# A change to a kernel

A Trainium2 kernel in raw Bass. Each change is traced through the code before it is run; then its result is given, and at the end why.

## The inputs

From the reference program:

~~~python
D_MODEL = 1024
BATCH = 1
SEQ = 256
DEPTH = 2
HEAD_DIM = 64
GROUP_WIDTH = D_MODEL // 2
GROUP_HEADS = GROUP_WIDTH // HEAD_DIM
RW_HEADS = GROUP_HEADS
RW_DIM = GROUP_WIDTH
DECAY_LORA = 64
AAA_LORA = 64
GATE_LORA = 128
RW_GN_EPS = 64e-5
MLA_HEADS = GROUP_HEADS
MLA_NOPE = HEAD_DIM
MLA_ROPE = HEAD_DIM // 2
MLA_V = HEAD_DIM
MLA_Q_RANK = D_MODEL // 4
MLA_KV_RANK = D_MODEL // 8
FOX_HEADS = GROUP_HEADS
FOX_DIM = GROUP_WIDTH
MOBA_HEADS = GROUP_HEADS
MOBA_DIM = GROUP_WIDTH
MOBA_BLOCK = 256
MOBA_TOPK = 3
MOBA_Q_CHUNK = 32
Q_BLOCK = 128
ROPE_THETA = 10000.0
NORM_EPS = 1e-6
D_FF = 256 * ((8 * D_MODEL // 3 + 255) // 256)
N_EXPERTS = 8
TOP_K = 2
D_EXPERT = 7 * D_MODEL // 2
RW_SIZES = (RW_DIM, RW_DIM, RW_DIM, DECAY_LORA, AAA_LORA, GATE_LORA)
RW_COLS = sum(RW_SIZES)
MLA_SIZES = (MLA_Q_RANK, MLA_KV_RANK, MLA_ROPE)
IN0_COLS = RW_COLS + sum(MLA_SIZES)
FOX_SIZES = (FOX_DIM, FOX_DIM, FOX_DIM, FOX_HEADS)
FOX_COLS = sum(FOX_SIZES)
D_MIX = D_MODEL
def setup_inputs(seed=0):
    out = dict(first_inputs(seed))
    for name, value in second_inputs(seed + 1).items():
        if name != "x":
            out[name + "_2"] = value
    return out
def setup_inputs(seed=0):
    import zlib
    import numpy as np
    out = dict(_drawn_inputs(seed))
    spreads = {}
    factors = {'rw_lnx_b_0': 2.743,
     'mla_qnorm_0': 2.702,
     'norm_gain_2': 4.323,
     'conv_b_2': 3.519,
     'gate_a_b_2': 35.868,
     'gate_x_b_2': 26.529}
    for name, (base, spread) in spreads.items():
        noise = np.random.default_rng([zlib.crc32(name.encode()), seed]).standard_normal(out[name].shape)
        drawn = base * np.exp(spread * noise) if base else spread * noise
        out[name] = __import__('jax').numpy.asarray(drawn.astype(out[name].dtype))
    for name, factor in factors.items():
        out[name] = (out[name] * factor).astype(out[name].dtype)
    return out
~~~

## The kernel

This version passes the check below. Parts that the changes do not touch are left out, as marked.

~~~python
from contextlib import ExitStack
import numpy as np
import concourse.bass as bass
from concourse import mybir
F32 = mybir.dt.float32
F32R = mybir.dt.float32r
BF16 = mybir.dt.bfloat16
I32 = mybir.dt.int32
ALU = mybir.AluOpType
ACT = mybir.ActivationFunctionType
AX_X = mybir.AxisListType.X
P = 128
T = 256
TT = T // P
D = 1024
DC = D // P
HD = 64
NH = 8
GW = NH * HD
GC = GW // P
E = 8
RING = 3
SLOT = 2048
SLOT_COLS = SLOT // DC
N_IN0, N_OUT, N_FFN, N_IN1 = 9, 4, 33, 12
FFN_STEPS = 11
MOE_STEPS = 14
MOE_SLOTS = 3 * MOE_STEPS
N_EARLY = N_IN0 + N_OUT + N_FFN + N_IN1 + N_OUT
N_MOE = E * MOE_SLOTS
N_IN2 = 14
N_LATE = 2 * (N_IN2 + N_OUT)
W_MOE = N_EARLY
W_LATE = N_EARLY + N_MOE
EPS = 1e-6
GN_EPS = 64e-5
NEG = -1e30
LAG = 3
NL = LAG + 2
LEVELS = (2, 4, 8, 16, 32, 64)
def rope_table(n_rot, theta, period, first=0):
    half = n_rot // 2
    inv = np.float32(theta) ** (-np.arange(0, n_rot, 2, dtype=np.float32) / np.float32(n_rot))
    ang = np.arange(T, dtype=np.float32)[None, :] * inv[:, None].astype(np.float32)
    cos, sin = np.ones((P, T), np.float32), np.zeros((P, T), np.float32)
    for f in range(P):
        if 0 <= f % period - first < n_rot:
            row = (f % period - first) % half
            cos[f], sin[f] = np.cos(ang[row]), np.sin(ang[row])
    return cos, sin
def rope_partner(n_rot, period, first=0):
    perm, half = np.zeros((P, P), np.float32), n_rot // 2
    for o in range(P):
        r = o % period - first
        if 0 <= r < half:
            perm[o + half, o] = -1.0
        elif half <= r < n_rot:
            perm[o - half, o] = 1.0
    return perm
# ... lines 60 to 73 left out
    count = ((gap >= 0) & (gap <= 128)) * 1.0 + ((gap >= 0) & (gap % 4 == 0)) + ((gap >= 0) & (gap % 16 == 0))
# ... lines 75 to 90 left out
PARAMS = dict(
# ... lines 92 to 95 left out
def program(nc, x_dram, const_dram, param_dram, w_dram, out_dram, const_at):
    ctx = ExitStack()
    with ctx:
        def sb(name, cols, dt=F32):
            return ctx.enter_context(nc.sbuf_tensor(name, [P, cols], dt))
        def sem(name):
            return ctx.enter_context(nc.semaphore(name))
        ring = sb("weight_ring", RING * SLOT)
        with nc.sbuf_tensor("rwkv_scratch", [P, 7168], F32) as scratch_b:
            pass
        whi = [sb(f"weights_high{i}", SLOT, F32R) for i in range(2)]
        wlo = [sb(f"weights_low{i}", SLOT, F32R) for i in range(2)]
        uhi_ = sb("operand_high", DC * T, F32R)
        ulo_ = sb("operand_low", DC * T, F32R)
# ... lines 110 to 112 left out
        cst = sb("constants", const_dram.shape[1])
        par = sb("parameters", param_dram.shape[1])
        tiny = sb("tiny", 192)
        zero16 = sb("zero16", P, BF16)
        passes_i = sb("expert_passes", 1, I32)
        ARENA = 15872
        with nc.sbuf_tensor("arena", [P, ARENA], F32) as arena:
            pass
        with ExitStack() as over:
            over.enter_context(nc.sbuf_tensor("arena_start", [P, ARENA - 2 * SLOT - 4 * 512], F32))
            whi.append(over.enter_context(nc.sbuf_tensor("weights_high2", [P, SLOT], F32R)))
            wlo.append(over.enter_context(nc.sbuf_tensor("weights_low2", [P, SLOT], F32R)))
            hhi = [over.enter_context(nc.sbuf_tensor(f"hidden_high{i}", [P, 512], F32R)) for i in range(2)]
            hlo = [over.enter_context(nc.sbuf_tensor(f"hidden_low{i}", [P, 512], F32R)) for i in range(2)]
        uT_ = sq_
        hT = hT_[:, :].rearrange("p (c t) -> p c t", c=DC)
        uT = sq_[:, :].rearrange("p (c t) -> p c t", c=DC)
        uhi = uhi_[:, :].rearrange("p (c t) -> p c t", c=DC)
        ulo = ulo_[:, :].rearrange("p (c t) -> p c t", c=DC)
# ... lines 132 to 135 left out
        def C(name):
            a, n = const_at[name]
            return cst[:, a:a + n]
        par_at, at = {}, 0
        for k, n in PARAMS.items():
            par_at[k] = (at, n)
            at += n
        def Pm(name):
            a, n = par_at[name]
            return par[:, a:a + n]
        def col(name, i):
            a, _ = par_at[name]
            return par[:, a + i:a + i + 1]
        class Arena:
            def __init__(self, start=0):
                self.at = start
            def take(self, n):
                a = self.at
                self.at += n
                assert self.at <= ARENA, self.at
                return arena[:, a:a + n]
        def chunks(ap, c):
            return ap.rearrange("p (c t) -> p c t", c=c)
        banks = [ctx.enter_context(nc.psum_tensor(f"bank{i}", [P, 512], F32)) for i in range(8)]
# ... lines 160 to 167 left out
        names = ("squares_ready", "std_ready", "u_half", "u_ready", "h_ready", "y_ready",
                 "zero_ready",
                 "lora_in", "kk_in", "decay_in", "exp_in", "exp_out", "keys_ready", "bonus_in",
                 "masked", "level_ct", "inv_update", "solve_x", "solve_u", "state_ready", "tok_ready",
                 "gn_in", "gn_sq", "gn_std", "gn_var", "kk_sq", "kk_std", "lru_arg",
                 "mla_sq", "mla_std", "mla_q", "mla_kv", "rope_in", "rope_done",
                 "nmax_ready", "exp_done", "rz_ready", "prob_ready",
                 "fox_z", "fox_e", "fox_d", "stick_z", "stick_l", "stick_n", "stick_arg", "stick_w",
                 "conv_done", "lru_gates", "lru_a", "lru_t", "lru_q", "lru_s", "lam_in", "lam_e", "lam_c",
                 "gate_raw", "gate_done",
                 "router_l", "router_e", "router_sel", "tok_major", "onehot", "onehot_g",
                 "moe_tab", "moe_gu", "moe_sig", "moe_hid", "moe_down", "moe_x", "moe_y", "moe_ytok",
                 "moe_gt", "moe_gtt", "moe_g", "moe_sc", "moe_add", "moe_end",
                 "act_hi", "act_lo", "moe_xh", "moe_h", "moe_tr", "moe_hh", "ffn_mid", "ffn_h", "ffn_hh", "moe_mid", "moe_act", "moe_vec", "ffn_gate", "ffn_gu", "ffn_sig", "ffn_hid", "ffn_down", "out_ready")
        S = {n: sem(n) for n in names}
        class Channel:
            def __init__(self, which, filled, freed):
                self.which, self.filled, self.freed, self.np, self.nc = which, filled, freed, 0, 0
            def claim(self, pe):
                n = self.np
                if n >= len(self.which):
                    pe.wait_ge(self.freed, n - len(self.which) + 1)
                return banks[self.which[n % len(self.which)]]
            def fill(self, ins):
                ins.then_inc(self.filled, 1)
                self.np += 1
                return self.np
            def take(self, eng):
                eng.wait_ge(self.filled, self.nc + 1)
                return banks[self.which[self.nc % len(self.which)]]
            def free(self, ins):
                ins.then_inc(self.freed, 1)
                self.nc += 1
                return self.nc
        A = Channel((0, 1, 6, 7), sem("psum_for_scalar"), sem("scalar_read_psum"))
        V = Channel((2, 3, 4, 5), sem("psum_for_vector"), sem("vector_read_psum"))
        class Step:
            def __init__(self, eng, chain):
                self.eng, self.chain, self.n, self.said = eng, chain, 0, {}
            def own(self, ins):
                self.n += 1
                ins.then_inc(self.chain, 1)
                self.eng.wait_ge(self.chain, self.n)
            def lone(self, ins):
                self.n += 1
                ins.then_inc(self.chain, 1)
            def settle(self):
                self.eng.wait_ge(self.chain, self.n)
            def say(self, ins, name):
                self.said[name] = self.said.get(name, 0) + 1
                ins.then_inc(S[name], 1)
            def wait_said(self, name):
                self.eng.wait_ge(S[name], self.said[name])
# ... lines 221 to 225 left out
        ATT = ar.at
# ... lines 227 to 249 left out
        KR = scratch_b[:, 2048:4096].rearrange("p (c a k t) -> p c a k t", c=GC, a=TT, k=2)
# ... lines 251 to 261 left out
        AT_A = arena[:, 0:14 * T]
# ... lines 263 to 268 left out
        AT = AT0.rearrange("p (h q s) -> p h q s", h=NH, q=4)
# ... lines 270 to 284 left out
        r1a, r1b = att_area[:, 0:2 * T], att_area[:, 2 * T:4 * T]
        am = Arena()
        ttok = am.take(TT * D).rearrange("p (a n) -> p a n", a=TT)
        lg = am.take(TT * E)
        big = am.take(TT * E * E)
        big2 = am.take(TT * E * E)
        rank, selm, ex, comb, posm = [am.take(TT * E) for _ in range(5)]
        cnt = am.take(E)
        table = am.take((2 * E + 1) * 4).rearrange("p (e k) -> p e k", e=2 * E + 1)
        cur = am.take(4)
        m0, den = am.take(TT), am.take(TT)
        mcnt = am.take(2)
        oh = am.take(TT * P).rearrange("p (a s) -> p a s", a=TT)
        ohg = am.take(TT * P).rearrange("p (a s) -> p a s", a=TT)
        ohgT = am.take(T)
        xg = am.take(DC * P).rearrange("p (c s) -> p c s", c=DC)
        ysl = am.take(D)
        sigb = [am.take(2 * T) for _ in range(2)]
        gtmp = [am.take(2 * T) for _ in range(2)]
        hf = [am.take(2 * T) for _ in range(2)]
        assert am.at <= ARENA - 2 * SLOT - 4 * 512
        ah = Arena()
        hq = chunks(ah.take(GC * T), GC)
        hk = chunks(ah.take(GC * T), GC)
        hv = ah.take(TT * GW).rearrange("p (a n) -> p a n", a=TT)
        hq2_ = ah.take(2 * GC * T)
        hq2 = hq2_.rearrange("p (q c t) -> p q c t", q=2, c=GC)
        gsig = chunks(hq2_, DC)
        gate = chunks(ah.take(DC * T), DC)
        bx = chunks(ah.take(2 * T), 2)
# ... lines 315 to 323 left out
        zb, zl, zw = [az.take(4 * 384).rearrange("p (h n) -> p h n", h=4) for _ in range(3)]
        assert max(ah.at, a1.at) <= ARENA - (NL + 4) * 384
        lam_t = tiny[:, 16:80]
        nmx = tiny[:, 80:96].rearrange("p (n k) -> p n k", k=2)
# ... lines 328 to 331 left out
        def slot(i):
            return ring[:, (i % RING) * SLOT:(i % RING + 1) * SLOT]
# ... lines 334 to 375 left out
        def _(pe):
            wn = [0, 0]
            def mm(out, lhsT, rhs, start=True, stop=True):
                return pe.matmul(out, lhsT, rhs, start=start, stop=stop, skip_group_check=True)
            def mm3(out, lhs, rhs, start, stop):
                mm(out, lhs[0], rhs[0], start=start, stop=False)
                mm(out, lhs[0], rhs[1], start=False, stop=False)
                return mm(out, lhs[1], rhs[0], start=False, stop=stop)
            def tr(out, in_):
                return pe.transpose(out, in_, C("ident"))
            def parts(n, bufs, inner):
                return [x[n % bufs][:, :].rearrange("p (c n) -> p c n", c=inner) for x in (whi, wlo)]
            halves = [0, 0]
            def operand_split():
                halves[0] += 2
                halves[1] += 1
                pe.wait_ge(S["act_lo"], halves[1])
            def second_half(c):
                if c == DC // 2 and halves[1] < halves[0]:
                    halves[1] += 1
                    pe.wait_ge(S["act_lo"], halves[1])
            def project(ch, late=0):
                n = wn[late]
                pe.wait_ge(split[late], n + 1)
                h, l = parts(n, 2, DC)
                bank = ch.claim(pe)[:, :].rearrange("p (j t) -> p j t", j=2)
                for j in range(2):
                    cols = slice(j * P, (j + 1) * P)
                    for c in range(DC):
                        second_half(c)
                        last = mm3(bank[:, j, :], (h[:, c, cols], l[:, c, cols]), (uhi[:, c, :], ulo[:, c, :]), c == 0, c == DC - 1)
                consumed[late, n] = (ch.filled, ch.fill(last))
                wn[late] += 1
            def project_tok(ch, late=0):
                n = wn[late]
                pe.wait_ge(split[late], n + 1)
                h, l = parts(n, 2, DC)
                bank = ch.claim(pe)[:, :].rearrange("p (a n) -> p a n", a=TT)
                for a in range(TT):
                    rows = slice(a * P, (a + 1) * P)
                    for c in range(DC):
                        second_half(c)
                        last = mm3(bank[:, a, :], (uhi[:, c, rows], ulo[:, c, rows]), (h[:, c, :], l[:, c, :]), c == 0, c == DC - 1)
                consumed[late, n] = (ch.filled, ch.fill(last))
                wn[late] += 1
            def norm(k):
                bank = A.claim(pe)
                for c in range(DC):
                    if c % 4 == 0:
                        pe.wait_ge(S["squares_ready"], 2 * k + c // 4 + 1)
                    last = mm(bank[:, 0:T], C("ones"), sq[:, c, :], start=(c == 0), stop=(c == DC - 1))
                A.fill(last)
# ... lines 428 to 448 left out
            def head_scores(q2, k):
                def go(h, bank):
                    q = q2[:, h % 2, h // 2, :]
                    mm(bank[:, 0:P], q[:, 0:P], k[:, h // 2, 0:P])
                    return mm(bank[:, P:P + T], q[:, P:T], k[:, h // 2, :])
                return go
            def rope(x, n, which):
                for c in range(0, n, 2):
                    bank = V.claim(pe)
                    V.fill(mm(bank[:, :], C(f"partner_{which}"), x[:, c:c + 2, :]))
# ... lines 459 to 494 left out
            def mla_scores(h, bank):
                mm(bank[:, 0:P], qh[:, h, 0:P], kh[:, h, 0:P])
                return mm(bank[:, P:P + T], qh[:, h, P:T], kh[:, h, :])
# ... lines 498 to 599 left out
            def out_projection(k, late=0):
                operand_split()
                for _ in range(N_OUT):
                    project(V, late)
# ... lines 604 to 624 left out
            def ffn_down(k, ahead, step):
                pe.wait_ge(split[0], ahead + (k + 1))
                h, l = parts(k, 2, 2)
                hh, hl = chunks(hhi[step % 2][:, :], 2), chunks(hlo[step % 2][:, :], 2)
                for f in range(2):
                    for c in range(DC):
                        cols = slice(c * P, (c + 1) * P)
                        last = mm3(banks[4 + c // 2][:, (c % 2) * T:(c % 2 + 1) * T], (h[:, f, cols], l[:, f, cols]),
                                   (hh[:, f, :], hl[:, f, :]), False, False)
                last.then_inc(S["ffn_down"], 1)
# ... lines 635 to 666 left out
            def fox_scores(h, bank):
                q = fq2[:, h % 2, h // 2, :]
                for lo, q0, nk in ((0, 0, P), (P, P, T)):
                    o = bank[:, lo:lo + nk]
                    mm(o, q[:, q0:q0 + P], fk[:, h // 2, 0:nk], stop=False)
                    last = mm(o, pick[:, h:h + 1].broadcast_to([P, P]), fnd[:, 0:nk], start=False)
                return last
# ... lines 674 to 686 left out
            for a in range(TT):
                for c4 in range(2):
# ... lines 689 to 691 left out
                    A.fill(last)
            pe.wait_ge(S["router_sel"], 1)
            bank = V.claim(pe)
            mm(bank[:, 0:E], C("mask4")[:, 0:P], selm[:, 0:E])
# ... lines 696 to 703 left out
            def moe_up(k, ahead, half, g):
                pe.wait_ge(split[0], ahead + (k + 1))
                h, l = parts(k, 3, DC)
                for c in range(DC):
                    last = mm3(banks[half][:, g * T:(g + 1) * T], (xhi[:, c, :], xlo[:, c, :]), (h[:, c, :], l[:, c, :]),
                               c == 0, c == DC - 1)
                if g:
                    last.then_inc(S["moe_gu"], 1)
            def moe_turn(count, half):
                pe.wait_ge(S["moe_h"], count)
                for f in range(2):
                    last = tr(banks[3][:, f * P:(f + 1) * P], hf[half][:, f * P:(f + 1) * P])
                last.then_inc(S["moe_tr"], 1)
            def moe_down(k, ahead, count, half):
                pe.wait_ge(S["moe_hid"], count)
                pe.wait_ge(split[0], ahead + (k + 1))
                h, l = parts(k, 3, 2)
                for f in range(2):
                    rows = slice(f * P, (f + 1) * P)
                    for o in range(2):
                        cols = slice(o * 512, (o + 1) * 512)
                        last = mm3(banks[4 + o][:, :], (hhi[half][:, rows], hlo[half][:, rows]), (h[:, f, cols], l[:, f, cols]),
                                   False, False)
                last.then_inc(S["moe_down"], 1)
            mm(banks[4][:, :], zero16[:, :], zero16[:, 0:1].broadcast_to([P, 512])).then_inc(S["moe_down"], 1)
            def gather(count):
                pe.wait_ge(S["onehot"], count)
                for c4 in range(2):
                    for c in range(4):
                        for a in range(TT):
                            cc = 4 * c4 + c
                            last = mm(banks[6 + c4][:, c * P:(c + 1) * P], ttok[:, a, cc * P:(cc + 1) * P], oh[:, a, :],
                                      start=(a == 0), stop=(a == 1))
                last.then_inc(S["moe_g"], 1)
            def open_outputs():
                for o in range(2):
                    mm(banks[4 + o][:, :], zero16[:, :], zero16[:, 0:1].broadcast_to([P, 512]), stop=False)
            gather(1)
            open_outputs()
            with pe.Fori(0, passes) as ps:
                with pe.Fori(0, E) as e:
                    ex_n = pe.snap(ps * E + e)
                    pe.wait_ge(S["moe_x"], ex_n + 1)
                    slots_n = pe.snap(ex_n * MOE_SLOTS)
                    steps_n = pe.snap(ex_n * MOE_STEPS)
                    k0 = N_EARLY
                    moe_up(k0, slots_n, 0, 0)
                    moe_up(k0 + 1, slots_n, 0, 1)
                    def step(k, slots_, steps_, s):
                        moe_up(k, slots_, (s + 1) % 2, 0)
                        moe_turn(steps_ + (s + 1), s % 2)
                        moe_up(k + 1, slots_, (s + 1) % 2, 1)
                        moe_down(k + 2, slots_, steps_ + (s + 1), s % 2)
                    with pe.Fori(0, (MOE_STEPS - 2) // 2) as it:
                        slots_i = pe.snap(slots_n + it * 6)
                        steps_i = pe.snap(steps_n + it * 2)
                        for s in range(2):
                            step(k0 + 2 + 3 * s, slots_i, steps_i, s)
                    s = MOE_STEPS - 2
                    step(k0 + 2 + 3 * s, slots_n, steps_n, s)
                    moe_turn(steps_n + MOE_STEPS, 1)
                    gather(ex_n + 2)
                    pe.wait_ge(S["onehot_g"], ex_n + 1)
                    for a in range(TT):
                        last = tr(banks[2][:, a * P:(a + 1) * P], ohg[:, a, :])
                    last.then_inc(S["moe_gt"], 1)
                    moe_down(k0 + MOE_SLOTS - 1, slots_n, steps_n + MOE_STEPS, 1)
                    pe.wait_ge(S["moe_ytok"], ex_n + 1)
                    for c2 in range(4):
                        bank = banks[c2]
                        for c in range(2):
                            cc = 2 * c2 + c
                            last = mm(bank[:, c * T:(c + 1) * T], ysl[:, cc * P:(cc + 1) * P], ohgT)
                        last.then_inc(S["moe_sc"], 1)
                    open_outputs()
                    pe.wait_ge(S["moe_add"], ex_n * 4 + 2)
            pe.wait_ge(S["moe_end"], 1)
            norm(4)
            for l in range(2):
                norm(5 + l)
                operand_split()
                for kind in ("q", "q", "k", "k", "v", "v", "g", "g", "x", "g", "q", "k", "v", "g"):
                    if kind == "v":
                        project_tok(A, 1)
                    else:
# ... lines 789 to 822 left out
        def _(act):
            st = Step(act, sem("scalar_step"))
            def a_(out, in_, f, **kw):
                return act.activation(out, in_, f, **kw)
            def evac(dst, width=512):
                bank = A.take(act)
                A.free(a_(dst, bank[:, 0:width], ACT.Copy))
            def hi(n, late=0):
                lands = late_landed if late else landed
                act.wait_ge(lands[n % RING], 16 * (n // RING + 1))
                if n >= 2:
                    act.wait_ge(*consumed[late, n - 2])
                a_(whi[n % 2][:, :], slot(n), ACT.Copy).then_inc(high[late], 1)
            def operand_hi(src, norm_k=None):
                for half, ready in enumerate(("u_half", "u_ready")):
                    if norm_k is not None:
                        act.wait_ge(S[ready], norm_k + 1)
                    cols = slice(half * 4 * T, (half + 1) * 4 * T)
                    st.say(a_(uhi_[:, cols], src[:, cols], ACT.Copy), "act_hi")
            def split_heads(q2):
                bank = A.take(act)
                b3 = bank[:, :].rearrange("p (c t) -> p c t", c=2)
                st.lone(a_(q2[0:HD, 0], b3[0:HD], ACT.Copy))
                A.free(a_(q2[HD:P, 1], b3[HD:P], ACT.Copy))
            def norm(k, h_done):
                if h_done:
                    act.wait_ge(S["h_ready"], h_done)
                for c4 in range(2):
                    st.say(a_(sq[:, 4 * c4:4 * c4 + 4, :], hT[:, 4 * c4:4 * c4 + 4, :], ACT.Square), "squares_ready")
                bank = A.take(act)
                A.free(a_(rstd(), bank[:, 0:T], ACT.Sqrt, scale=1.0 / D, bias=epscol))
                done["norm", k] = A.nc
            def rstd():
                return yc_[:, 0:T]
# ... lines 857 to 861 left out
            def attention(n0):
                done["attention", n0] = A.nc
                for i in range(NH + LAG):
                    if i >= LAG:
                        evac(PTs[(i - LAG) % 4], 384)
                    if i < NH:
                        n = n0 + i
                        act.wait_ge(S["nmax_ready"], n + 1)
                        st.lone(a_(Lg[i % NL][:, 0:P], Lg[i % NL][:, 0:P], ACT.Exp, bias=nmx[:, i, 0:1], accum_out=zsum[:, i, 0:1]))
                        st.say(a_(Lg[i % NL][:, P:384], Lg[i % NL][:, P:384], ACT.Exp, bias=nmx[:, i, 1:2], accum_out=zsum[:, i, 1:2]), "exp_done")
# ... lines 872 to 961 left out
            def loop_hi(k, turns, bufs):
                act.wait_ge(landed[k % RING], turns * 16 + 16 * (k // RING + 1))
                a_(whi[k % bufs][:, :], slot(k), ACT.Copy).then_inc(high[0], 1)
            w0 = N_IN0 + N_OUT
            with act.Fori(0, FFN_STEPS // 2) as it:
# ... lines 967 to 1003 left out
            for a in range(TT):
                for c4 in range(2):
                    evac(ttok[:, a, c4 * 512:(c4 + 1) * 512])
            act.wait_ge(S["router_l"], 1)
            st.say(a_(ex, ex, ACT.Exp), "router_e")
            act.wait_ge(flag_ready, 1)
            passes = act.value_load(passes_i[0:1, 0:1], min_val=1, max_val=2)
            k0 = N_EARLY
            def gathered(count):
                act.wait_ge(S["moe_g"], count)
                a_(uhi_[:, 0:512], banks[6][:, :], ACT.Copy).then_inc(S["moe_act"], 1)
                a_(uhi_[:, 512:1024], banks[7][:, :], ACT.Copy).then_inc(S["moe_xh"], 1)
            act.wait_ge(S["moe_down"], 1)
            loop_hi(k0, 0, 3)
            loop_hi(k0 + 1, 0, 3)
            gathered(1)
            with act.Fori(0, passes) as ps:
                with act.Fori(0, E) as e:
                    ex_n = act.snap(ps * E + e)
                    slots_t = act.snap(ex_n * (MOE_SLOTS // RING))
                    steps_n = act.snap(ex_n * MOE_STEPS)
                    act.wait_ge(S["moe_down"], steps_n + 1)
                    loop_hi(k0 + 2, slots_t, 3)
                    def step(k, turns, steps_, s, ahead):
                        act.wait_ge(S["moe_gu"], steps_ + (s + 1))
                        a_(sigb[s % 2][:, 0:T], banks[s % 2][:, 0:T], ACT.Sigmoid).then_inc(S["moe_sig"], 1)
                        loop_hi(k, turns, 3)
                        act.wait_ge(S["moe_down"], steps_ + (s + 1))
                        loop_hi(k + 1, turns, 3)
                        act.wait_ge(S["moe_tr"], steps_ + (s + 1))
                        a_(hhi[s % 2][:, 0:T], banks[3][:, 0:T], ACT.Copy).then_inc(S["moe_hh"], 1)
                        if ahead:
                            loop_hi(k + 2, turns, 3)
                    with act.Fori(0, (MOE_STEPS - 2) // 2) as it:
                        turns_i = act.snap(slots_t + it * 2)
                        steps_i = act.snap(steps_n + it * 2)
                        for s in range(2):
                            step(k0 + 3 + 3 * s, turns_i, steps_i, s, True)
                    step(k0 + MOE_SLOTS - 3, slots_t, steps_n, MOE_STEPS - 2, False)
                    act.wait_ge(S["moe_gu"], steps_n + MOE_STEPS)
                    a_(sigb[1][:, 0:T], banks[1][:, 0:T], ACT.Sigmoid).then_inc(S["moe_sig"], 1)
                    loop_hi(k0 + MOE_SLOTS - 1, slots_t, 3)
                    loop_hi(k0 + MOE_SLOTS, slots_t, 3)
                    act.wait_ge(S["moe_tr"], steps_n + MOE_STEPS)
                    a_(hhi[1][:, 0:T], banks[3][:, 0:T], ACT.Copy).then_inc(S["moe_hh"], 1)
                    gathered(ex_n + 2)
                    act.wait_ge(S["moe_down"], steps_n + MOE_STEPS)
                    loop_hi(k0 + MOE_SLOTS + 1, slots_t, 3)
                    act.wait_ge(S["moe_gt"], ex_n + 1)
                    a_(ohgT, banks[2][:, 0:T], ACT.Copy).then_inc(S["moe_act"], 1)
                    act.wait_ge(S["moe_down"], steps_n + (MOE_STEPS + 1))
                    a_(ysl[:, 0:512], banks[4][:, :], ACT.Copy).then_inc(S["moe_act"], 1)
                    a_(ysl[:, 512:1024], banks[5][:, :], ACT.Copy).then_inc(S["moe_ytok"], 1)
            hi(0, 1)
            hi(1, 1)
            norm(4, 4)
            for l in range(2):
                norm(5 + l, 5 + l)
                operand_hi(uT_, 5 + l)
                wl = l * (N_IN2 + N_OUT)
                for i, (dst, n) in enumerate(((hq, 0), (hq, 2), (hk, 0), (hk, 2), (hv, 0), (hv, 1), (gate, 0), (gate, 2),
                               (bx, 0), (gate, 4), (cq2, 0), (ck, 0), (cv, 0), (gate, 6))):
                    if dst is cq2:
                        split_heads(cq2)
                        hi(wl + 2 + i, 1)
                        continue
                    bank = A.take(act)
                    if dst is hv or dst is cv:
                        A.free(a_(dst[:, :, n * T:(n + 1) * T], bank[:, :].rearrange("p (a n) -> p a n", a=TT), ACT.Copy))
                    elif dst is gate:
                        st.lone(a_(gsig[:, n:n + 2, :], bank[:, :], ACT.Sigmoid))
                        A.free(a_(dst[:, n:n + 2, :], bank[:, :], ACT.Copy))
                    else:
                        A.free(a_(dst[:, n:n + 2, :], bank[:, :], ACT.Copy))
                    hi(wl + 2 + i, 1)
                st.settle()
# ... lines 1080 to 1112 left out
        def _(dve):
# ... lines 1114 to 1123 left out
            def norm(k, a_count, dst=None, name="u_ready"):
                dst = uT if dst is None else dst
                dve.wait_ge(A.freed, a_count)
                st.own(dve.reciprocal(rstd, rstd))
                for c in range(DC):
                    ins = stt(dst[:, c, :], hT[:, c, :], col("gains", k * DC + c), rstd, ALU.mult, ALU.mult)
                    if c == DC - 1:
                        st.say(ins, name)
                    elif c == DC // 2 - 1:
                        st.say(ins, "u_half")
                    else:
                        st.lone(ins)
                st.settle()
            def lo(n, late=0):
                dve.wait_ge(high[late], n + 1)
                tt(wlo[n % 2][:, :], slot(n), whi[n % 2][:, :].bitcast(F32), ALU.subtract).then_inc(split[late], 1)
            def operand_lo(src):
                for half in range(2):
                    cols = slice(half * 4 * T, (half + 1) * 4 * T)
                    dve.wait_ge(S["act_hi"], st.said.get("act_lo", 0) + 1)
                    st.say(tt(ulo_[:, cols], src[:, cols], uhi_[:, cols].bitcast(F32), ALU.subtract), "act_lo")
            def attention(n0, scale, mask, y0):
                m384 = C(mask)
                for i in range(NH + LAG + 2):
# ... lines 1148 to 1177 left out
            def clear_halves(q2):
                st.lone(dve.memset(q2[HD:P, 0], 0.0))
                st.lone(dve.memset(q2[0:HD, 1], 0.0))
            def residual(ahead, late=0):
                for n in range(N_OUT):
                    if n:
                        lo_if(ahead + n - 1, late)
                    bank = V.take(dve)
                    ins = tt(hT[:, 2 * n:2 * n + 2, :], hT[:, 2 * n:2 * n + 2, :], bank[:, :], ALU.add)
                    V.free(ins)
                dve.wait_ge(V.freed, V.nc)
                st.say(dve.memset(tiny[:, 135:136], 0.0), "h_ready")
                lo_if(ahead + N_OUT - 1, late)
            def lo_if(n, late):
                if n < (N_LATE if late else N_EARLY):
                    lo(n, late)
# ... lines 1194 to 1352 left out
            def loop_lo(k, ahead, bufs):
                dve.wait_ge(high[0], ahead + (k + 1))
                tt(wlo[k % bufs][:, :], slot(k), whi[k % bufs][:, :].bitcast(F32), ALU.subtract).then_inc(split[0], 1)
            def ffn_step(s, n):
                dve.wait_ge(S["ffn_sig"], n)
                tt(gtmp[s], sigb[s], banks[s][:, :], ALU.mult).then_inc(S["ffn_mid"], 1)
                dve.wait_ge(S["ffn_mid"], n)
                tt(hf[s], gtmp[s], banks[2 + s][:, :], ALU.mult).then_inc(S["ffn_h"], 1)
                dve.wait_ge(S["ffn_h"], n)
                cp(hhi[s][:, :], hf[s]).then_inc(S["ffn_hh"], 1)
                dve.wait_ge(S["ffn_hh"], n)
                tt(hlo[s][:, :], hf[s], hhi[s][:, :].bitcast(F32), ALU.subtract).then_inc(S["ffn_hid"], 1)
            w0 = N_IN0 + N_OUT
            with dve.Fori(0, FFN_STEPS // 2) as it:
# ... lines 1367 to 1431 left out
            st.say(ts(selm, rank, 1.5, None, ALU.is_lt), "router_sel")
            st.wait_said("router_sel")
            dve.wait_ge(S["router_e"], 1)
            st.own(tt(comb, ex, selm, ALU.mult))
            c3 = comb.rearrange("p (a e) -> p a e", a=TT)
# ... lines 1437 to 1443 left out
            dve.wait_ge(V.freed, V.nc)
            st.own(ts(rank, selm, -1e4, 1e4, ALU.mult, ALU.add))
            st.own(tt(posm, posm, rank, ALU.add))
            for a in range(TT):
                st.lone(cp(table[:, 0:E, a], posm[:, a * E:(a + 1) * E]))
                st.lone(ts(table[:, E:2 * E, a], posm[:, a * E:(a + 1) * E], -float(P), None, ALU.add))
                st.lone(cp(table[:, 0:E, 2 + a], comb[:, a * E:(a + 1) * E]))
                st.lone(cp(table[:, E:2 * E, 2 + a], comb[:, a * E:(a + 1) * E]))
            st.lone(dve.memset(table[:, 2 * E:2 * E + 1, :], -1.0))
            st.own(dve.tensor_reduce(mcnt[:, 0:1], cnt, AX_X, ALU.max))
            st.own(ts(mcnt[:, 1:2], mcnt[:, 0:1], P + 0.5, 1.0, ALU.is_gt, ALU.add))
            cp(passes_i[:, :], mcnt[:, 1:2]).then_inc(flag_ready, 1)
            dve.wait_ge(flag_ready, 1)
            passes = dve.value_load(passes_i[0:1, 0:1], min_val=1, max_val=2)
            k0 = N_EARLY
            def choose(expert, count):
                cp(cur, table[:, bass.ds(expert, 1), :].rearrange("p o k -> p (o k)")).then_inc(S["moe_tab"], 1)
                dve.wait_ge(S["moe_tab"], count)
                ts(oh[:, 0, :], C("slot_iota"), cur[:, 0:1], None, ALU.is_equal).then_inc(S["moe_vec"], 1)
                ts(oh[:, 1, :], C("slot_iota"), cur[:, 1:2], None, ALU.is_equal).then_inc(S["onehot"], 1)
            def gathered(count):
                dve.wait_ge(S["moe_xh"], count)
                tt(ulo_[:, 0:512], banks[6][:, :], uhi_[:, 0:512].bitcast(F32), ALU.subtract).then_inc(S["moe_vec"], 1)
                tt(ulo_[:, 512:1024], banks[7][:, :], uhi_[:, 512:1024].bitcast(F32), ALU.subtract).then_inc(S["moe_x"], 1)
            choose(0, 1)
            loop_lo(k0, 0, 3)
            loop_lo(k0 + 1, 0, 3)
            gathered(1)
            with dve.Fori(0, passes) as ps:
                with dve.Fori(0, E) as e:
                    ex_n = dve.snap(ps * E + e)
                    dve.wait_ge(S["onehot"], ex_n + 1)
                    ts(ohg[:, 0, :], oh[:, 0, :], cur[:, 2:3], None, ALU.mult).then_inc(S["moe_vec"], 1)
                    ts(ohg[:, 1, :], oh[:, 1, :], cur[:, 3:4], None, ALU.mult).then_inc(S["onehot_g"], 1)
                    slots_n = dve.snap(ex_n * MOE_SLOTS)
                    steps_n = dve.snap(ex_n * MOE_STEPS)
                    loop_lo(k0 + 2, slots_n, 3)
                    def hidden(steps_, s):
                        n, h = steps_ + (s + 1), s % 2
                        dve.wait_ge(S["moe_sig"], n)
                        tt(gtmp[h][:, 0:T], sigb[h][:, 0:T], banks[h][:, 0:T], ALU.mult).then_inc(S["moe_mid"], 1)
                        dve.wait_ge(S["moe_mid"], n)
                        tt(hf[h][:, 0:T], gtmp[h][:, 0:T], banks[h][:, T:2 * T], ALU.mult).then_inc(S["moe_h"], 1)
                    def hidden_low(steps_, s):
                        n, h = steps_ + (s + 1), s % 2
                        dve.wait_ge(S["moe_hh"], n)
                        tt(hlo[h][:, 0:T], banks[3][:, 0:T], hhi[h][:, 0:T].bitcast(F32), ALU.subtract).then_inc(S["moe_hid"], 1)
                    with dve.Fori(0, (MOE_STEPS - 2) // 2) as it:
                        slots_i = dve.snap(slots_n + it * 6)
                        steps_i = dve.snap(steps_n + it * 2)
                        for s in range(2):
                            hidden(steps_i, s)
                            loop_lo(k0 + 3 + 3 * s, slots_i, 3)
                            loop_lo(k0 + 4 + 3 * s, slots_i, 3)
                            hidden_low(steps_i, s)
                            loop_lo(k0 + 5 + 3 * s, slots_i, 3)
                    hidden(steps_n, MOE_STEPS - 2)
                    loop_lo(k0 + MOE_SLOTS - 3, slots_n, 3)
                    choose(ex_n + 1, ex_n + 2)
                    loop_lo(k0 + MOE_SLOTS - 2, slots_n, 3)
                    hidden_low(steps_n, MOE_STEPS - 2)
                    hidden(steps_n, MOE_STEPS - 1)
                    loop_lo(k0 + MOE_SLOTS - 1, slots_n, 3)
                    hidden_low(steps_n, MOE_STEPS - 1)
                    loop_lo(k0 + MOE_SLOTS, slots_n, 3)
                    gathered(ex_n + 2)
                    loop_lo(k0 + MOE_SLOTS + 1, slots_n, 3)
                    for c2 in range(4):
                        bank = banks[c2]
                        dve.wait_ge(S["moe_sc"], ex_n * 4 + (c2 + 1))
                        tt(hT[:, 2 * c2:2 * c2 + 2, :], hT[:, 2 * c2:2 * c2 + 2, :], bank[:, :], ALU.add).then_inc(S["moe_add"], 1)
            st.say(dve.memset(tiny[:, 160:161], 0.0), "moe_end")
            st.say(dve.memset(tiny[:, 156:157], 0.0), "h_ready")
            lo(0, 1)
            lo(1, 1)
            norm(4, done["norm", 4], dst=hT, name="u_ready")
            st.wait_said("u_ready")
            st.say(dve.memset(tiny[:, 157:158], 0.0), "h_ready")
            for l in range(2):
# ... lines 1523 to 1529 left out
                L = lambda i: lam_t[:, 2 * i:2 * i + 2]
                st.own(ts(L(2), lam, -1.0, None, ALU.mult))
                st.say(tt(L(0), L(2), lam, ALU.max), "lam_in")
                dve.wait_ge(S["lam_e"], l + 1)
                st.own(ts(L(3), L(1), 2.0, None, ALU.add))
                st.own(dve.reciprocal(L(3), L(3)))
                st.own(tt(L(3), L(3), L(1), ALU.mult))
# ... lines 1537 to 1595 left out
        def _(pool):
            st = Step(pool, sem("pool_step"))
            for n in range(5 * NH):
                i = n % NH
                pool.wait_ge(S["rz_ready"], n + 1)
                st.lone(pool.tensor_scalar(Lg[i % NL][:, 0:P], Lg[i % NL][:, 0:P], rz[:, i, 0:1], 1.0, ALU.mult, ALU.mult))
                st.say(pool.tensor_scalar(Lg[i % NL][:, P:384], Lg[i % NL][:, P:384], rz[:, i, 1:2], 1.0, ALU.mult, ALU.mult), "prob_ready")
def kernel(**inputs):
# ... lines 1604 to 1606 left out
    def feature_major(v):
        return v.reshape(-1, P).T
    def slots(m):
        return m.reshape(DC, P, -1, SLOT_COLS).transpose(2, 1, 0, 3).reshape(-1, P, SLOT)
    def down_slots(m):
        return m.reshape(-1, 2, P, D).transpose(0, 2, 1, 3).reshape(-1, P, SLOT)
    def swiglu_slots(g, u, d):
        g, u, d = slots(g), slots(u), down_slots(d)
        order = [g[0], u[0]]
        for i in range(1, len(g)):
            order += [g[i], u[i], d[i - 1]]
        return np.stack(order + [d[-1]])
# ... lines 1619 to 1628 left out
    def uq():
        m = np.pad(w["mla_wuq_0"].reshape(256, NH, 96), ((0, 0), (0, 0), (0, 32)))
        return m.reshape(2, P, NH * P).transpose(1, 0, 2).reshape(P, -1)
    def ukv():
        m = w["mla_wukv_0"].reshape(P, NH, 128)
        k = np.pad(m[:, :, :64], ((0, 0), (0, 0), (0, 64)))
        return np.concatenate([k.reshape(P, NH * P), m[:, :, 64:].reshape(P, GW)], 1)
    def block_diagonal(m):
        out = np.zeros((P, 2, 2, P), np.float32)
        for l in range(2):
            for n in range(4):
                h = n % 2
                out[h * 64:h * 64 + 64, l, n // 2, h * 64:h * 64 + 64] = m[l, n]
        return out.reshape(P, -1)
    def rows(m):
        return m.reshape(DC, P, -1).transpose(1, 0, 2).reshape(P, -1)
# ... lines 1645 to 1661 left out
    const_at, at = {}, 0
# ... lines 1663 to 1671 left out
    args = [nc.dram_tensor(k, v.shape, F32, kind="ExternalInput").ap() for k, v in arrays.items()]
    out = nc.dram_tensor("out_dram", (P, DC * T), F32, kind="ExternalOutput").ap()
# ... lines 1674 to 1678 left out
~~~

## The check

Each version is built for the chip and then run in the instruction-level simulator with its race detector on. The run must end, and the outputs must be finite and agree with the reference within bounds. A version can fail by a data race, a semaphore race, a deadlock, NaN or inf, wrong values, a read of memory that it has not written, or a refusal by the build. The simulator fills memory that was never written with NaN and refuses most reads of bytes that still belong to an earlier tile.

## Change 1, to the kernel above

~~~diff
--- before.py
+++ after.py
@@ -119,7 +119,10 @@
         with nc.sbuf_tensor("arena", [P, ARENA], F32) as arena:
             pass
         with ExitStack() as over:
-            over.enter_context(nc.sbuf_tensor("arena_start", [P, ARENA - 2 * SLOT - 4 * 512], F32))
+            over.enter_context(nc.sbuf_tensor("arena_start", [P, ARENA - 2 * SLOT - 4 * 512 - 2 * D - T], F32))
+            yhi = over.enter_context(nc.sbuf_tensor("expert_out_high", [P, D], F32R))
+            ylo = over.enter_context(nc.sbuf_tensor("expert_out_low", [P, D], F32R))
+            ohT = over.enter_context(nc.sbuf_tensor("onehot_turned", [P, T], F32R))
             whi.append(over.enter_context(nc.sbuf_tensor("weights_high2", [P, SLOT], F32R)))
             wlo.append(over.enter_context(nc.sbuf_tensor("weights_low2", [P, SLOT], F32R)))
             hhi = [over.enter_context(nc.sbuf_tensor(f"hidden_high{i}", [P, 512], F32R)) for i in range(2)]
@@ -175,7 +178,7 @@
                  "fox_z", "fox_e", "fox_d", "stick_z", "stick_l", "stick_n", "stick_arg", "stick_w",
                  "conv_done", "lru_gates", "lru_a", "lru_t", "lru_q", "lru_s", "lam_in", "lam_e", "lam_c",
                  "gate_raw", "gate_done",
-                 "router_l", "router_e", "router_sel", "tok_major", "onehot", "onehot_g",
+                 "router_l", "router_e", "router_sel", "tok_major", "onehot", "moe_yhi", "moe_ohT",
                  "moe_tab", "moe_gu", "moe_sig", "moe_hid", "moe_down", "moe_x", "moe_y", "moe_ytok",
                  "moe_gt", "moe_gtt", "moe_g", "moe_sc", "moe_add", "moe_end",
                  "act_hi", "act_lo", "moe_xh", "moe_h", "moe_tr", "moe_hh", "ffn_mid", "ffn_h", "ffn_hh", "moe_mid", "moe_act", "moe_vec", "ffn_gate", "ffn_gu", "ffn_sig", "ffn_hid", "ffn_down", "out_ready")
@@ -295,14 +298,11 @@
         m0, den = am.take(TT), am.take(TT)
         mcnt = am.take(2)
         oh = am.take(TT * P).rearrange("p (a s) -> p a s", a=TT)
-        ohg = am.take(TT * P).rearrange("p (a s) -> p a s", a=TT)
-        ohgT = am.take(T)
-        xg = am.take(DC * P).rearrange("p (c s) -> p c s", c=DC)
-        ysl = am.take(D)
+        gslot = am.take(2)
         sigb = [am.take(2 * T) for _ in range(2)]
         gtmp = [am.take(2 * T) for _ in range(2)]
         hf = [am.take(2 * T) for _ in range(2)]
-        assert am.at <= ARENA - 2 * SLOT - 4 * 512
+        assert am.at <= ARENA - 2 * SLOT - 4 * 512 - 2 * D - T
         ah = Arena()
         hq = chunks(ah.take(GC * T), GC)
         hk = chunks(ah.take(GC * T), GC)
@@ -748,6 +748,11 @@
                     steps_n = pe.snap(ex_n * MOE_STEPS)
                     k0 = N_EARLY
                     moe_up(k0, slots_n, 0, 0)
+                    for a in range(TT):
+                        tr(banks[2][:, a * P:(a + 1) * P], oh[:, a, :])
+                    for a in range(TT):
+                        last = mm(banks[2][:, T:T + 1], oh[:, a, :], cur[:, 2 + a:3 + a], start=(a == 0), stop=(a == TT - 1))
+                    last.then_inc(S["moe_gt"], 1)
                     moe_up(k0 + 1, slots_n, 0, 1)
                     def step(k, slots_, steps_, s):
                         moe_up(k, slots_, (s + 1) % 2, 0)
@@ -763,17 +768,15 @@
                     step(k0 + 2 + 3 * s, slots_n, steps_n, s)
                     moe_turn(steps_n + MOE_STEPS, 1)
                     gather(ex_n + 2)
-                    pe.wait_ge(S["onehot_g"], ex_n + 1)
-                    for a in range(TT):
-                        last = tr(banks[2][:, a * P:(a + 1) * P], ohg[:, a, :])
-                    last.then_inc(S["moe_gt"], 1)
                     moe_down(k0 + MOE_SLOTS - 1, slots_n, steps_n + MOE_STEPS, 1)
-                    pe.wait_ge(S["moe_ytok"], ex_n + 1)
+                    pe.wait_ge(S["moe_ytok"], ex_n * 2 + 2)
+                    pe.wait_ge(S["moe_ohT"], ex_n + 1)
                     for c2 in range(4):
                         bank = banks[c2]
                         for c in range(2):
                             cc = 2 * c2 + c
-                            last = mm(bank[:, c * T:(c + 1) * T], ysl[:, cc * P:(cc + 1) * P], ohgT)
+                            mm(bank[:, c * T:(c + 1) * T], yhi[:, cc * P:(cc + 1) * P], ohT[:, :], stop=False)
+                            last = mm(bank[:, c * T:(c + 1) * T], ylo[:, cc * P:(cc + 1) * P], ohT[:, :], start=False)
                         last.then_inc(S["moe_sc"], 1)
                     open_outputs()
                     pe.wait_ge(S["moe_add"], ex_n * 4 + 2)
@@ -1024,6 +1027,9 @@
                     steps_n = act.snap(ex_n * MOE_STEPS)
                     act.wait_ge(S["moe_down"], steps_n + 1)
                     loop_hi(k0 + 2, slots_t, 3)
+                    act.wait_ge(S["moe_gt"], ex_n + 1)
+                    a_(gslot[:, 0:1], banks[2][:, T:T + 1], ACT.Copy).then_inc(S["moe_act"], 1)
+                    a_(ohT[:, :], banks[2][:, 0:T], ACT.Copy).then_inc(S["moe_ohT"], 1)
                     def step(k, turns, steps_, s, ahead):
                         act.wait_ge(S["moe_gu"], steps_ + (s + 1))
                         a_(sigb[s % 2][:, 0:T], banks[s % 2][:, 0:T], ACT.Sigmoid).then_inc(S["moe_sig"], 1)
@@ -1049,11 +1055,9 @@
                     gathered(ex_n + 2)
                     act.wait_ge(S["moe_down"], steps_n + MOE_STEPS)
                     loop_hi(k0 + MOE_SLOTS + 1, slots_t, 3)
-                    act.wait_ge(S["moe_gt"], ex_n + 1)
-                    a_(ohgT, banks[2][:, 0:T], ACT.Copy).then_inc(S["moe_act"], 1)
                     act.wait_ge(S["moe_down"], steps_n + (MOE_STEPS + 1))
-                    a_(ysl[:, 0:512], banks[4][:, :], ACT.Copy).then_inc(S["moe_act"], 1)
-                    a_(ysl[:, 512:1024], banks[5][:, :], ACT.Copy).then_inc(S["moe_ytok"], 1)
+                    for o in range(2):
+                        a_(yhi[:, o * 512:(o + 1) * 512], banks[4 + o][:, :], ACT.Copy, scale=gslot[:, 0:1]).then_inc(S["moe_yhi"], 1)
             hi(0, 1)
             hi(1, 1)
             norm(4, 4)
@@ -1456,7 +1460,9 @@
             dve.wait_ge(flag_ready, 1)
             passes = dve.value_load(passes_i[0:1, 0:1], min_val=1, max_val=2)
             k0 = N_EARLY
-            def choose(expert, count):
+            def choose(expert, count, used=None):
+                if used is not None:
+                    dve.wait_ge(S["moe_gt"], used)
                 cp(cur, table[:, bass.ds(expert, 1), :].rearrange("p o k -> p (o k)")).then_inc(S["moe_tab"], 1)
                 dve.wait_ge(S["moe_tab"], count)
                 ts(oh[:, 0, :], C("slot_iota"), cur[:, 0:1], None, ALU.is_equal).then_inc(S["moe_vec"], 1)
@@ -1472,9 +1478,6 @@
             with dve.Fori(0, passes) as ps:
                 with dve.Fori(0, E) as e:
                     ex_n = dve.snap(ps * E + e)
-                    dve.wait_ge(S["onehot"], ex_n + 1)
-                    ts(ohg[:, 0, :], oh[:, 0, :], cur[:, 2:3], None, ALU.mult).then_inc(S["moe_vec"], 1)
-                    ts(ohg[:, 1, :], oh[:, 1, :], cur[:, 3:4], None, ALU.mult).then_inc(S["onehot_g"], 1)
                     slots_n = dve.snap(ex_n * MOE_SLOTS)
                     steps_n = dve.snap(ex_n * MOE_STEPS)
                     loop_lo(k0 + 2, slots_n, 3)
@@ -1499,7 +1502,7 @@
                             loop_lo(k0 + 5 + 3 * s, slots_i, 3)
                     hidden(steps_n, MOE_STEPS - 2)
                     loop_lo(k0 + MOE_SLOTS - 3, slots_n, 3)
-                    choose(ex_n + 1, ex_n + 2)
+                    choose(ex_n + 1, ex_n + 2, ex_n + 1)
                     loop_lo(k0 + MOE_SLOTS - 2, slots_n, 3)
                     hidden_low(steps_n, MOE_STEPS - 2)
                     hidden(steps_n, MOE_STEPS - 1)
@@ -1508,6 +1511,11 @@
                     loop_lo(k0 + MOE_SLOTS, slots_n, 3)
                     gathered(ex_n + 2)
                     loop_lo(k0 + MOE_SLOTS + 1, slots_n, 3)
+                    for o in range(2):
+                        cols = slice(o * 512, (o + 1) * 512)
+                        dve.wait_ge(S["moe_yhi"], ex_n * 2 + (o + 1))
+                        stt(ylo[:, cols], banks[4 + o][:, :], gslot[:, 0:1], yhi[:, cols].bitcast(F32), ALU.mult, ALU.subtract)\
+                            .then_inc(S["moe_ytok"], 1)
                     for c2 in range(4):
                         bank = banks[c2]
                         dve.wait_ge(S["moe_sc"], ex_n * 4 + (c2 + 1))
~~~

### Trace

1. Hunks, in order.
 - Overlay: `arena_start` shrinks by `2 * D - T` more terms; F32R tensors `yhi`, `ylo` (1024 columns each) and `ohT` (256) precede `weights_high2`.
 - Names: `onehot_g` goes; `moe_yhi` and `moe_ohT` come.
 - Arena `am`: `ohg`, `ohgT`, `xg`, `ysl` go; `gslot` (2 columns) comes; the bound falls by 2304.
 - PE, expert start: two transposes of `oh` into bank 2 columns 0:256, two matmuls into column 256, then `moe_gt`.
 - PE, expert end: the old transpose goes; waits on `moe_ytok` and `moe_ohT`; the scatter uses `yhi`, `ylo`, `ohT`.
 - ACT, expert start: bank 2 goes to `gslot` and `ohT`. ACT, expert end: scaled copies of banks 4 and 5 go to `yhi`.
 - DVE: `choose` gains a wait on `moe_gt`; the `ohg` products and their `onehot` wait go; two `stt` write `ylo`; the four adds follow as before.

2. Space and overlay. The new tensors add 1024 + 1024 + 256 = 2304 columns, exactly what `arena_start` loses, so `weights_high2` keeps its place. The sum for `am` is 2048 + 16 + 128 + 128 + 80 + 8 + 68 + 4 + 4 + 2 + 256 + 2 + 3072 = 5816. The new bound is 15872 - 4096 - 2048 - 2304 = 7424, so the assert holds with more than 6 KiB to spare. `yhi` starts at 7424, above every `am` tile.

3. Is the bank 2 accumulation right? The transposes fill columns 0:256. The matmul with `start=True` then writes column 256. The Trainium skill (PSUM) says a first matmul clears the bank's bits, not its data, so the transposed values stay. The second, with `start=False`, finds column 256 set and adds. The result is, per slot, the sum over both token halves of one-hot times gate. Column 256 ends at byte 1028 of the 2048-byte bank. Values and shapes are correct.

4. Are `oh` and `cur` ready for PE? Expert 0 follows `gather(1)`, which waits `onehot` >= 1; that increment comes after `moe_tab` was waited, so `cur` is complete. Expert 1 follows `gather(2)`, which waits `onehot` >= 2. Expert 15 of a second pass follows `gather(16)`. The rewrite in expert 0 is `choose(1, 2, 1)`, which waits `moe_gt` >= 1, raised by the last of the four PE instructions reading `oh` and `cur`. In-order matmul completion covers the first three. This closes, and the removed DVE wait on `onehot` guarded only the removed products.

5. Who used bank 2 last when the new transposes write it? At the end of expert 0 PE writes banks 0, 1, 2, 3 in the scatter, raising `moe_sc` to 1, 2, 3, 4. DVE reads them with:
 `dve.wait_ge(S["moe_sc"], ex_n * 4 + (c2 + 1))`
 `tt(hT[...], hT[...], bank[:, :], ALU.add).then_inc(S["moe_add"], 1)`
 Bank 2's read is the third add and brings `moe_add` to 3. PE meanwhile runs `open_outputs()` on banks 4 and 5 and then `pe.wait_ge(S["moe_add"], ex_n * 4 + 2)`, which is >= 2. That proves the reads of banks 0 and 1 only.

6. Does a later PE wait cover add 3 before the transposes of expert 1? There are two candidates.
 - `pe.wait_ge(S["moe_x"], 2)`: raised by `gathered(2)` in DVE's expert 0, which stands before the four adds.
 - `moe_up(k0, slots_n, 0, 0)` waits `split[0]` >= 42 + k0 + 1. Its increment is `loop_lo(k0 + MOE_SLOTS, slots_n, 3)` of DVE's expert 0, also before the adds.
 The next instruction is `tr(banks[2][:, a * P:(a + 1) * P], oh[:, a, :])`, with no wait. Nothing requires the third add to have finished reading bank 2. The matmuls of `moe_up` into bank 0 take time, but they carry no edge from DVE.

7. Did the earlier code have such an edge? Its first bank 2 write in expert 1 was near the expert's end, after `moe_turn` waited `moe_h`, which DVE raises in `hidden` after all four adds in its strict queue. Bank 3 still has that cover: `moe_turn(15, 0)` waits `moe_h` >= 15. Bank 1 is covered by `moe_add` >= 2. Only bank 2 moved ahead of it. The same gap recurs at experts 2 to 7 and across the pass boundary: after expert 7 the wait is 30, while bank 2's read is count 31. Expert 0 itself has no preceding scatter, so the first exposure is expert 1.

8. ACT's new reads of bank 2. They wait `moe_gt` >= `ex_n + 1`, so they follow the PE writes. The scatter's bank 2 rewrite waits `moe_ohT` >= `ex_n + 1`, whose in-order increment also covers `gslot`. No deadlock: ACT first does `loop_hi(k0 + 2)`, needing the old `moe_down`, and PE needs only `moe_x` and `split` for k0 to raise `moe_gt`.

9. `gslot` as a scale. ACT writes it at expert start and reads it at the end. The Trainium skill (VectorE) warns that a same-engine scalar operand needs ordering. Here ACT's wait on `moe_down` >= `steps_n + 15` follows PE's wait on `moe_hid`, DVE's wait on `moe_hh`, and a later ACT instruction, so the write is complete. DVE reads it after `moe_yhi`. The next rewrite follows the next `moe_gt`, after PE's `moe_ytok` wait.

10. Banks 4 and 5. ACT copies bank 4, `moe_yhi` reaches 1, and DVE then reads bank 4 while ACT may read bank 5: different banks. DVE waits for count 2 before bank 5. PE waits `moe_ytok` >= 2 before the scatter and `open_outputs()`, so both are free. The `stt` has one PSUM tensor, one SBUF tensor and an SBUF scalar, a legal mix. Reuse of `yhi` and `ylo` follows PE's later `moe_down` increments, after the scatter.

11. Scatter values. `yhi` + `ylo` equals gate times output, and `ohT` holds exact ones and zeros; the two accumulated matmuls give the weighted scatter. No value error appears.

12. Weighing. The counts, values and space hold. Steps 5 and 6 leave PE's bank 2 transposes of expert 1 unordered with DVE's third add of expert 0: a write after read of the same bytes, and a possible bank conflict. The missing edge exists on every schedule even if timing usually hides it. The forecast is a data race on bank 2, with no earlier fault in the printed lines.

Verdict before the run: it fails with a data race (chance of passing: 6 in 100).

### Result

The version failed with a data race.

~~~text
PsumBankConflict: PSUM bank conflict (core 0): PE WRITE(bank2) and the earlier DVE READ(bank2) both use PSUM bank 2, partitions 0-31, and nothing orders them: the earlier instruction is DVE instruction #631 and engine PE is only synchronized with DVE instructions through #630.
Prior Instruction I-7856 : DVE TensorTensor wait:S[moe_sc]>=R[DVE_tmp_7853] out=[dt.float32@hT_set+1024:[[2048, 128], [1, 512]]] in=[dt.float32@hT_set+1024:[[2048, 128], [1, 512]], dt.float32@bank2_set:[[512, 128], [1, 512]]] op=AluOpType.add  update:S[moe_add]++1
Current Instruction I-3320 :  PE Matmult out=[dt.float32@bank2_set:[[512, 128], [1, 128]]] in=[dt.float32@constants_set:[[5832, 128], [1, 128]], dt.float32@arena_set+2486:[[15872, 128], [1, 128]]] start_tensor_calc=True stop_tensor_calc=True is_transpose=True tile_size=(128, 128) tile_position=(0, 0) 
~~~

## Trying a fix

Steps 5 to 7 found this. PE's transpose I-3320 overwrites bank 2, which DVE's add I-7856, #631, still reads; PE is synchronized only through #630, the second add. The expert's closing `moe_add` wait must count the third; bank 3 remains covered through `moe_h`.

~~~diff
--- before.py
+++ after.py
@@ -780,5 +780,5 @@
                         last.then_inc(S["moe_sc"], 1)
                     open_outputs()
-                    pe.wait_ge(S["moe_add"], ex_n * 4 + 2)
+                    pe.wait_ge(S["moe_add"], ex_n * 4 + 3)
             pe.wait_ge(S["moe_end"], 1)
             norm(4)
~~~

Count `ex_n * 4 + 3` includes the bank 2 add, so every later transpose follows it, across both loops too. PE has already raised all four `moe_sc` counts, and the adds need nothing else from PE, so no deadlock arises. The fourth increment follows the third on DVE and is harmless to the wait. Space is unchanged. The remaining risk is a fault in the unprinted late code, hidden by the first stop. Chance of passing: 92 in 100.

The patched version passed the check.

The pass confirms that `ex_n * 4 + 3` orders bank 2's third add before the next expert's transposes, and that no further fault stopped the run; the patched version was not run on a chip. The patch cures the fault. It gives up the third add's overlap with the next `moe_up(k0, slots_n, 0, 0)`; with the old closing wait kept, a further wait for `ex_n * 4` right before the transposes would keep that freedom. That count also includes the fourth add, which the transposes do not need.

## Why change 1 failed

Two engines on one PSUM bank and quadrant must be ordered: that is the rule in the message and in the Trainium skill on PSUM, and the hardware does not arbitrate. Before the change, PE's first bank 2 write of an expert came after `moe_turn` had waited `moe_h`, which DVE raises after the previous expert's four adds. On a chip the two accesses could collide, or the add could read columns that the transposes had already overwritten.

The trace in hindsight. Steps 5 and 6 decided it: they weighed the wait of `ex_n * 4 + 2` against bank 2's third add, and showed that neither `moe_x` nor `split[0]` covers it. Step 7 correctly names the former cover.

Step 1 is false where it says "`arena_start` shrinks by `2 * D - T` more terms": the loss is 2 * 1024 + 256 = 2304 columns, as step 2 has it. Step 2's sum of 5816 recounts, and its terms before `oh` give 2486, the offset in the message.

The patched version keeps the change's other new accesses, so their orders in steps 4 and 8 to 10 held in its simulator run.

To carry over. When a PSUM write is moved earlier in a loop body, recount which of the other engines' accesses to that bank the waits before its new place prove, the previous trip's last wait among them. A count that covers banks 0 and 1 does not cover bank 2, and an increment raised before those reads gives no cover.
